# A change to a kernel

A Trainium2 kernel in raw Bass. Each change is traced through the code before it is run; then its result is given, and at the end why.

## The inputs

From the reference program:

~~~python
D_MODEL = 1024
BATCH = 1
SEQ = 256
DEPTH = 2
N_HEADS = 16
HEAD_DIM = D_MODEL // N_HEADS
N_KV_HEADS = 4
GROUP = N_HEADS // N_KV_HEADS
ROT_DIM = HEAD_DIM // 4
ROPE_THETA = 500000.0
WINDOW = 128
BLOCK = 128
CONV_WIDTH = D_MODEL
CONV_K = 3
D_FF = -(-8 * D_MODEL // (3 * 256)) * 256
Q_W = N_HEADS * HEAD_DIM
KV_W = N_KV_HEADS * HEAD_DIM
IN_COLS = Q_W + 2 * KV_W + 3 * CONV_WIDTH + 2 * D_MODEL
RMS_EPS = 1e-6
NEG_INF = -1e30
CHUNK = 64
N_A_LAYERS = DEPTH // 2
N_B_LAYERS = DEPTH - N_A_LAYERS
EPS = 1e-6
MA_HEADS = 8
MA_QK = 64
MA_V = D_MODEL // MA_HEADS
MA_CONV = 4
MA_QK_COLS = 2 * MA_HEADS * MA_QK
MA_PROJ = MA_QK_COLS + 2 * D_MODEL + 2 * MA_HEADS
SB_HEADS = 16
SB_DIM = D_MODEL // SB_HEADS
SB_BLOCK = 128
PEER_HEADS = 8
PEER_NKEYS = 128
PEER_EXPERTS = PEER_NKEYS * PEER_NKEYS
PEER_QDIM = 256
PEER_TOPK = 16
PEER_BLOCK = 128
_drawn_inputs = setup_inputs
def setup_inputs(seed=0):
    out = dict(first_inputs(seed))
    for name, value in second_inputs(seed + 1).items():
        if name != "x":
            out[name + "_2"] = value
    return out
def setup_inputs(seed=0):
    import zlib
    import numpy as np
    out = dict(_drawn_inputs(seed))
    spreads = {}
    factors = {'attn_sink': 8.0,
     'ada_b_2': 8.0,
     'norm_mix_g_2': 8.0,
     'norm_ffn_g_2': 8.0,
     'ma_hnorm_g_2': 8.0,
     'kv_ada_b_2': 8.0,
     'kv_norm_g_2': 8.0,
     'k_norm_g_2': 8.0,
     'sb_q_norm_g_2': 8.0}
    for name, (base, spread) in spreads.items():
        noise = np.random.default_rng([zlib.crc32(name.encode()), seed]).standard_normal(out[name].shape)
        drawn = base * np.exp(spread * noise) if base else spread * noise
        out[name] = __import__('jax').numpy.asarray(drawn.astype(out[name].dtype))
    for name, factor in factors.items():
        out[name] = (out[name] * factor).astype(out[name].dtype)
    return out
~~~

## The kernel

This version passes the check below. Parts that the changes do not touch are left out, as marked.

~~~python
import math
from contextlib import ExitStack
import numpy as np
import concourse.bass as bass
from concourse import mybir
F32 = mybir.dt.float32
F32R = mybir.dt.float32r
I32 = mybir.dt.int32
U32 = mybir.dt.uint32
ALU = mybir.AluOpType
ACT = mybir.ActivationFunctionType
AX = mybir.AxisListType
P = 128
D = 1024
SEQ = 256
NT = SEQ // P
KC = D // P
DEPTH = 2
# ... lines 19 to 26 left out
EPS = 1e-6
NEG = -1e30
R, B = 3, 4
COLS = 512
SLOTS_A = 36
Q_S, KV_S, CB_S, CC_S, CX_S, GA_S, GB_S = 0, 2, 3, 5, 7, 9, 11
CONVP_S, ATTNP_S, OUT_S, FFN_S, DOWN_S = 13, 15, 17, 19, 30
Q0, KV0, CB0, CC0, CX0, GA0, GB0 = 0, 1024, 1536, 2560, 3584, 4608, 5632
DOWN_PIECES = [(0, 8), (8, 8), (16, 6)]
HALVES = 2 * SLOTS_A
HI, LEAD = 4, 3
FFN_H, DOWN_H = 2 * FFN_S, 2 * DOWN_S
ROWS_BY = [[(t, half) for t in range(NT) for half in range(2)], [(t, half) for half in range(2) for t in range(NT)]]
ROOTS = "abs_reciprocal_sqrt_and_small"
# ... lines 41 to 44 left out
LSTM_HEADS, LSTM_QK, LSTM_V, LSTM_CONV = 8, 64, 128, 4
SB_HEADS, SB_DIM = 16, 64
PEER_HEADS, NKEYS, TOPK = 8, 128, 16
# ... lines 48 to 51 left out
PICKS = PEER_HEADS * TOPK
RING = 8
HALF_RING = RING // 2
PART = 2
# ... lines 56 to 92 left out
def build(nc, ins, out):
    ctx = ExitStack()
    with ctx:
        def sem(name):
            return ctx.enter_context(nc.semaphore(name))
        def psum(name):
            return ctx.enter_context(nc.psum_tensor(name, [P, 512], F32))
        def sb(name, shape, dt=F32, stack=ctx):
            return stack.enter_context(nc.sbuf_tensor(name, shape, dt))
        def twice(name, shape, stack=ctx):
# ... lines 103 to 108 left out
        xn = sb("xn", [P, NT, D], F32, normed)
        normed.close()
        flo_b = sb("flo_b", [P, KC, SEQ], F32R)
        hT, hT_r = twice("hT", [P, KC, SEQ])
# ... lines 113 to 117 left out
        rsb = sb("rsb", [P, 32])
# ... lines 119 to 122 left out
        ssm = sb("ssm", [P, NT, 2])
        rsm = sb("rsm", [P, NT])
        ms = sb("ms", [P, NT])
        junk = sb("junk", [P, D])
        rsv, rsa = sb("rsv", [P, 32]), sb("rsa", [P, 32])
        first = ExitStack()
        def sa(name, shape, dt=F32):
            return sb(name, shape, dt, first)
        post_gain = sa("rows", [P, 2, D])
        crow = sa("crow", [P, D])
# ... lines 133 to 138 left out
        def st(name, shape, dt=F32):
# ... lines 140 to 150 left out
        S = st("S", [P, 2, NT, SEQ])
# ... lines 152 to 160 left out
        sgb = st("sgb", [P, KC, SEQ])
# ... lines 162 to 164 left out
        hhi = sa("hhi", [P, KC, SEQ], F32R)
# ... lines 166 to 173 left out
            return upper_of(n).rearrange("p k n -> p (k n)").rearrange("p (k n) -> p k n", n=COLS // 2)
# ... lines 175 to 180 stand in the diff
            return sb(name, shape, dt, lstm)
        biglm = sl("biglm", [P, 3 * P])
        wg, wg_lo = twice("wg", [P, KC, 2 * LSTM_HEADS], lstm)
# ... lines 184 to 191 left out
        so = sl("so", [P, NT, D])
        numS = sl("numS", [P, LSTM_HEADS, NT, LSTM_V + 1])
        gi, gf, ge, gl, gb_, gg, gM, gm, gone = [sl(n, [LSTM_HEADS, SEQ]) for n in
                                                 ("gi", "gf", "ge", "gl", "gb_", "gg", "gM", "gm", "gone")]
        gcol = sl("gcol", [P, 4, LSTM_HEADS])
        Dt = sl("Dt", [P, 2, 3 * P])
        Pl = sl("Pl", [P, 2, 3 * P])
        dcol = sl("dcol", [P, LSTM_HEADS, NT])
        rcol = sl("rcol", [P, LSTM_HEADS * NT])
        lstm.close()
        def se(name, shape, dt=F32):
# ... lines 203 to 232 left out
        def sk(name, shape, dt=F32):
            return sb(name, shape, dt)
        after = sk("after", [P, P])
# ... lines 236 to 248 left out
        pr = [psum(f"pr{i}") for i in range(4)]
        psc, ppt, po = pr[0:2], pr[2], pr[3]
        w_in_slot = [sem(f"w_in_slot{i}") for i in range(B)]
# ... lines 252 to 254 left out
        cols_in, gain_in = sem("cols_in"), [sem("gain_in0"), sem("gain_in1")]
        cols_free, gain_free = sem("cols_free"), [sem("gain_free0"), sem("gain_free1")]
        pd_full, pd_free = sem("pd_full"), sem("pd_free")
        pa_full, pa_free = sem("pa_full"), sem("pa_free")
        x_ready = sem("x_ready")
        ss_ready = sem("ss_ready")
        xn_ready = sem("xn_ready")
        hT_ready, hT_upper = sem("hT_ready"), sem("hT_upper")
# ... lines 263 to 268 left out
        o_used = sem("o_used")
# ... lines 270 to 272 left out
        sig_ready = sem("sig_ready")
        yconv_ready = sem("yconv_ready")
        mix_ready = sem("mix_ready")
        row_full, row_read = sem("row_full"), sem("row_read")
        ssm_ready = sem("ssm_ready")
        silu_ready, silu_free = sem("silu_ready"), sem("silu_free")
        f_ready = sem("f_ready")
# ... lines 280 to 286 stand in the diff
        adab_in = sem("adab_in")
# ... lines 288 to 292 left out
        if_full, if_abs, if_log, if_sum, if_exp = sem("if_full"), sem("if_abs"), sem("if_log"), sem("if_sum"), sem("if_exp")
# ... lines 294 to 296 left out
        num_ready, so_ready, y_rows = sem("num_ready"), sem("so_ready"), sem("y_rows")
# ... lines 298 to 327 left out
        def weights_of(n):
            lo, hi = half_of(n, wring_r)
# ... lines 330 to 334 left out
        def place(j):
# ... lines 336 to 341 stand in the diff
            def load(l, i, parts):
                sp.wait_ge(w_free, l * SLOTS_A + i + 1)
                for dst, src in parts:
                    sp.dma_start(dst, src).then_inc(w_in_slot[i % R], 16)
            def cut(w, l, c0, n, k0=0, k=KC):
                v = w[bass.ds(l, 1), k0 * P:(k0 + k) * P, c0:c0 + n]
                return v.rearrange("a (k p) n -> p (a k) n", p=P)
            def params(l):
                sp.wait_ge(cols_free, l + 1)
                sp.dma_start(cols[:, :], ins["cols_a"][bass.ds(l, 1)].rearrange("a p n -> p (a n)")).then_inc(cols_in, 16)
                sp.dma_start(sinks[:, :], ins["attn_sink"][bass.ds(l, 1), :].partition_broadcast(P).rearrange("p a h -> p (a h)")).then_inc(cols_in, 16)
            def gain(l, n):
                sp.wait_ge(gain_free[n], l + 1)
                sp.dma_start(post_gain[:, n, :], ins[("g_post_mix", "g_post_ffn")[n]][bass.ds(l, 1), :]
                             .partition_broadcast(P).rearrange("p a h -> p (a h)")).then_inc(gain_in[n], 16)
# ... lines 357 to 414 left out
        def landed(i):
            n = 0
            for j in range(i + 1):
                if j % R == i % R:
                    n += 32 if FFN_S <= j < DOWN_S else 16
            return n
# ... lines 421 to 425 left out
        def _(pe):
# ... lines 427 to 443 left out
                        count[0] = 0
# ... lines 445 to 460 stand in the diff
            def seq_of(v):
                return (lambda k: v[:, :, k, :]) if v is x_hi else (lambda k: v[:, k, 0:SEQ])
            def tile_of(v, t):
                return (lambda k: v[:, t, k, :]) if v is x_hi else (lambda k: v[:, k, t * P:(t + 1) * P])
            def transposes(u, base, src, dst_full):
                ring, full, free = base
                pe.wait_ge(free, u + 1)
                return [nc.tensor.transpose(ring[:, i * P:(i + 1) * P], src(i), ident[:, :]) for i in range(4)][-1].then_inc(full, 1)
            with pe.Fori(0, DEPTH) as l:
                nd, na = [0], [0]
                def split(n):
                    pe.wait_ge(wlo_ready, l * HALVES + n + 1)
                def bank_d():
                    u = nd[0]
                    nd[0] += 1
                    pe.wait_ge(pd_free, l * D_UNITS + u + 1)
                    return pd[u % 2]
# ... lines 478 to 482 left out
                def norm_transposes(n, t):
                    pe.wait_ge(xn_ready, NT * (2 * l + n) + t + 1)
                    for j in range(2):
                        b = bank_d()
                        for i in range(4):
# ... lines 488 to 497 stand in the diff
                    norm_transposes(0, t)
                for i in (Q_S, Q_S + 1, KV_S):
                    banks = [bank_a(), bank_a()]
# ... lines 501 to 509 stand in the diff
                for n in range(2 * CB_S, 2 * CC_S):
                    col_unit(bank_a(), n, x_hi, x_lo, pa_full)
# ... lines 512 to 573 left out
                for j in range(KC // 2):
                    b = bank_a()
                    for i in range(4):
                        c, t = 2 * j + i // 2, i % 2
# ... lines 578 to 586 stand in the diff
                        for n in (2 * (OUT_S + half), 2 * (OUT_S + half) + 1):
                            if t == 0:
# ... lines 589 to 595 stand in the diff
                                half_done(n)
                def split_row_outputs():
                    for n in range(DOWN_H, HALVES):
# ... lines 599 to 604 left out
                        if n == DOWN_H:
                            pe.wait_ge(row_read, 4 * (2 * l + 1) + 4)
                        for t in range(NT):
                            cut = slice(t * P, (t + 1) * P)
                            for k in range(nk):
                                for q, (f, w) in enumerate(((fhi[:, k0 + k, cut], w_hi), (fhi[:, k0 + k, cut], w_lo), (flo(k0 + k)[:, cut], w_hi))):
                                    last = k0 + k == FC - 1 and q == 2
                                    m = mm(pr[2 * t + half][:, :], f, w[:, k, :], start=(k0 + k == 0 and q == 0), stop=last)
# ... lines 613 to 622 stand in the diff
                    for g in range(2):
# ... lines 624 to 630 left out
                for i in range(FFN_S, DOWN_S):
# ... lines 632 to 637 stand in the diff
                            m = split_products(banks[c], n, c)
                            if n % 2:
                                m.then_inc(pd_full, 1)
# ... lines 641 to 645 left out
            def bank_d():
                u = nd[0]
                nd[0] += 1
                pe.wait_ge(pd_free, u + 1)
                return pd[u % 2]
# ... lines 651 to 744 left out
                    key_bank(q, q4)
# ... lines 746 to 752 stand in the diff
                for c in range(2):
                    i = columns_product(b, m, c, seq_of(x_hi), seq_of(x_lo))
                i.then_inc(pd_full, 1)
                half_done(m)
            pe.wait_ge(wg_ready, 1)
# ... lines 758 to 763 left out
            for j in range(2, 4):
                banks = [bank_a(), bank_a()]
# ... lines 766 to 945 left out
        def _(act):
            act.sem_inc(pa_free, 2)
            def squares(e, t):
                act.wait_ge(x_ready, NT * e + t + 1)
                nc.scalar.activation(junk[:, :], x[:, t, :], ACT.Square, accum_out=ssx[:, t:t + 1])
                act.drain()
                nc.scalar.activation(rsx[:, t:t + 1], ssx[:, t:t + 1], ACT.Abs_reciprocal_sqrt, bias=EPS, scale=1.0 / D).then_inc(ss_ready, 1)
                act.drain()
# ... lines 954 to 966 stand in the diff
                na = [0]
# ... lines 968 to 972 left out
                def row_square(n, k):
                    t, half = ROWS_BY[n][k]
                    act.wait_ge(row_full, 4 * (2 * l + n) + k + 1)
                    nc.scalar.activation(junk[:, (half) * 512:(half + 1) * 512], pr[2 * t + half][:, :], ACT.Square,
                                         accum_out=ssm[:, t, half:half + 1])
                    act.drain()
                    if half == 0:
                        nc.scalar.activation(ms[:, t:t + 1], ssm[:, t, 0:1], ACT.Identity, bias=EPS, scale=1.0 / D)
                    else:
                        nc.scalar.activation(rsm[:, t:t + 1], ssm[:, t, 1:2], ACT.Abs_reciprocal_sqrt, bias=ms[:, t:t + 1],
                                             scale=1.0 / D).then_inc(ssm_ready, 1)
                    act.drain()
                def upper(n):
                    act.wait_ge(half_used, l * HALVES + n + 1)
                    i = n // 2
                    if n % 2 == 0:
                        act.wait_ge(w_in_slot[i % R], l * LANDED_LAYER[i % R] + landed(i))
                    cast_half(n)
                def tile_upper(n, t):
                    for j in range(2):
# ... lines 993 to 1000 stand in the diff
# ... lines 1001 to 1056 left out
                for u in range(FC):
                    if u % 2 == 0:
                        upper(FFN_H + u + LEAD)
                    act.wait_ge(pd_full, l * D_UNITS + 20 + u + 1)
                    act.wait_ge(silu_free, l * FC + u + 1)
                    nc.scalar.activation(silu[:, u % 2, :], pd[u % 2][:, 0:SEQ], ACT.Silu).then_inc(silu_ready, 1)
                    if u % 2:
                        upper(FFN_H + u + LEAD)
# ... lines 1065 to 1078 stand in the diff
                u = na[0]
# ... lines 1080 to 1130 left out
            def gelus(tt, k):
                while gated[0] < (tt * PICKS + k) // PART:
# ... lines 1133 to 1138 left out
                    for i in range(p, p + PART):
                        nc.scalar.activation(gel[:, i:i + 1], gel[:, i:i + 1], ACT.Copy,
                                             scale=wexp[:, g * PART // PICKS % NT, i // TOPK, i % TOPK:i % TOPK + 1])
                    act.drain()
                    for q in range(g * PART, (g + 1) * PART):
                        if q >= DIAGS:
                            act.wait_ge(rows_free, q - DIAGS + 1)
                        nc.scalar.activation(diag[:, q % DIAGS, :], ident[:, :], ACT.Copy, scale=gel[:, q % PICKS:q % PICKS + 1]).then_inc(diag_ready, 1)
            def upper(m):
                act.wait_ge(half_used, DEPTH * HALVES + m + 1)
# ... lines 1149 to 1154 stand in the diff
                act.wait_ge(pd_full, u + 1)
                for i in range(4):
                    c = 4 + i
                    nc.scalar.activation(hT[:, c, t * P:(t + 1) * P], pd[u % 2][:, i * P:(i + 1) * P], ACT.Identity,
                                         scale=modA[:, 0, c:c + 1], bias=adac[:, c:c + 1])
                act.drain().then_inc(hT_upper, 1)
                for j in (1, 0):
                    c, cut = slice(4 * j, 4 * j + 4), slice(t * P, (t + 1) * P)
# ... lines 1163 to 1169 stand in the diff
                upper(m)
# ... lines 1171 to 1177 left out
            def v_rows(j, t):
                nc.scalar.copy(vaug[:, t, 4 * j:4 * j + 4, 0:LSTM_V], take().rearrange("p (h v) -> p h v", v=LSTM_V)).then_inc(pa_free, 1)
# ... lines 1180 to 1185 left out
            upper(9)
# ... lines 1187 to 1198 stand in the diff
                    nc.scalar.activation(Dt[:, h % 2, :], Dt[:, h % 2, :], ACT.Exp, scale=-1.0).then_inc(d_ready, 1)
                if h:
# ... lines 1201 to 1208 left out
                    if p % 4 >= 2:
                        u, t = 8 + p // 4 * NT + p % NT, p % NT
                        act.wait_ge(pd_full, DEPTH * D_UNITS + u + 1)
# ... lines 1212 to 1218 stand in the diff
            act.drain().then_inc(grows_ready, 1)
            upper(15)
# ... lines 1221 to 1234 left out
            def second_layer(t):
                tile_squares(t, experts_done)
                cut = slice(t * P, (t + 1) * P)
# ... lines 1238 to 1290 left out
                second_layer(t)
# ... lines 1292 to 1298 stand in the diff
            pool.wait_ge(c_ready, 1)
            with pool.Fori(0, ADA_CHUNKS // 2) as i:
                for a in range(2):
                    pool.wait_ge(ada_free, 2 * i + a + 1)
                    pool.sem_inc(wait_seen, 1)
                    pool.dma_start(aring[:, a, :], ins["ada_rows"][bass.ds(2 * i + a, 1)].rearrange("a p n -> p (a n)")).then_inc(ada_in[a], 16)
# ... lines 1305 to 1318 left out
        def _(dve):
# ... lines 1320 to 1330 left out
            def rsqrt(y, total, n, eps=EPS):
                w = total.shape[1]
                v, a = rsv[:, 0:w], rsa[:, 0:w]
                y, total = y[:, 0:w], total[:, 0:w]
                nc.vector.tensor_scalar(v, total, 1.0 / n, eps, ALU.mult, ALU.add)
                dve.drain()
                nc.vector.tensor_scalar(a.bitcast(I32), v.bitcast(I32), 1, None, ALU.arith_shift_right)
                dve.drain()
                nc.vector.tensor_scalar(y.bitcast(I32), a.bitcast(I32), -1.0, float(0x5F3759DF), ALU.mult, ALU.add)
                dve.drain()
                for _ in range(3):
                    nc.vector.scalar_tensor_tensor(a, y, -0.5, y, ALU.mult, ALU.mult)
                    dve.drain()
                    nc.vector.tensor_tensor(a, a, v, ALU.mult)
                    dve.drain()
# ... lines 1346 to 1352 stand in the diff
                dve.drain()
                nc.vector.scalar_tensor_tensor(y, a, 1.5, y, ALU.add, ALU.mult)
                dve.drain()
            def normed_rows(e, t):
                dve.wait_ge(ss_ready, NT * e + t + 1)
                nc.vector.tensor_scalar(rsv[:, 0:1], ssx[:, t:t + 1], 1.0 / D, EPS, ALU.mult, ALU.add)
                refined(rsx[:, t:t + 1], rsv[:, 0:1])
                nc.vector.tensor_scalar(xn[:, t, :], x[:, t, :], rsx[:, t:t + 1], None, ALU.mult).then_inc(xn_ready, 1)
# ... lines 1361 to 1370 stand in the diff
                nada = [0]
                def modulation(n):
                    for _ in range(n):
                        j = nada[0]
                        nada[0] += 1
                        dve.wait_ge(ada_in[j % 2], 16 * (ADA_LAYER // 2) * l + 16 * (j // 2) + 16)
                        nc.vector.tensor_tensor_reduce(out=aring[:, j % 2, :], in0=aring[:, j % 2, :], in1=crow[:, :], scale=1.0, scalar=0.0,
                                                       op0=ALU.mult, op1=ALU.add, accum_out=adal[:, j:j + 1]).then_inc(ada_free, 1)
                def take():
                    u = nd[0]
                    nd[0] += 1
                    dve.wait_ge(pd_full, l * D_UNITS + u + 1)
                    return pd[u % 2]
# ... lines 1384 to 1390 stand in the diff
                        c, g = slice(4 * j, 4 * j + 4), (G_PRE, G_FFN)[n] + 4 * j
                        gb = cols[:, g:g + 4].unsqueeze(2).to_broadcast([P, 4, P])
# ... lines 1393 to 1415 stand in the diff
                nc.vector.memset(uT[:, :, 0:1], 0.0)
# ... lines 1417 to 1427 stand in the diff
                HK = HEADS + KV_HEADS
# ... lines 1429 to 1444 left out
                dve.drain()
# ... lines 1446 to 1451 stand in the diff
                    nc.vector.tensor_tensor(es[:, :, :], es[:, :, :], den[:, 4 * g:4 * g + 4, :], ALU.add)
# ... lines 1453 to 1502 left out
                for s in range(16):
# ... lines 1504 to 1514 left out
                        conv_split(s - 8)
# ... lines 1516 to 1521 stand in the diff
                        dve.sem_inc(es_sum, 1)
                n0 = 2 * CONVP_S + LEAD
                for j in range(4):
# ... lines 1525 to 1527 left out
                    v = sgb[:, 2 * j:2 * j + 2, :].rearrange("p c n -> p (c n)")
# ... lines 1529 to 1547 stand in the diff
                    if j == 0:
# ... lines 1549 to 1554 left out
                    nc.vector.tensor_tensor(v, v, w, ALU.add)
                    dve.drain()
# ... lines 1557 to 1576 stand in the diff
                for u in range(FC):
# ... lines 1578 to 1587 left out
                    nc.vector.tensor_tensor(flo(u), f, fhi[:, u, :], ALU.subtract).then_inc(f_ready, 1)
# ... lines 1589 to 1605 stand in the diff
                u = nd[0]
                nd[0] += 1
                dve.wait_ge(pd_full, u + 1)
# ... lines 1609 to 1614 left out
            for n in range(5):
                c = KV_ADA + KC if n == 4 else ((n // 2) * 6 + 3 * (n % 2) + 1) * KC
                g = N_KV if n == 4 else (N_MIX, N_FFN)[n % 2] + (n // 2) * KC
# ... lines 1618 to 1623 stand in the diff
            def gated_half(t, g, half):
                c = slice(half * 512, (half + 1) * 512)
                b = take()
                nc.vector.tensor_tensor(xn[:, t, c], b[:, :], grows[:, g, c], ALU.mult).then_inc(pd_free, 1)
            def gated_sum(t, done):
                dve.drain()
                nc.vector.tensor_tensor(x[:, t, :], x[:, t, :], xn[:, t, :], ALU.add).then_inc(done, 1)
# ... lines 1631 to 1669 left out
            for t in range(NT):
# ... lines 1671 to 1676 left out
                dve.sem_inc(pd_free, 1)
# ... lines 1678 to 1689 stand in the diff
            nc.vector.tensor_tensor(wg_lo[:, :, :], wg[:, :, :], wg_hi[:, :, :], ALU.subtract).then_inc(wg_ready, 1)
# ... lines 1691 to 1697 left out
            def lstm_conv(j):
                for k in range(LSTM_CONV):
                    for c in range(2):
                        cc = 2 * j + c
                        w = cols2[:, LCONV + LSTM_CONV * cc + k:LCONV + LSTM_CONV * cc + k + 1]
                        dst = qkT[:, cc, :] if k == LSTM_CONV - 1 else lcv[:, c, :]
                        if k == 0:
                            nc.vector.tensor_scalar(dst, preT[:, cc, 0:SEQ], w, None, ALU.mult)
                        else:
                            nc.vector.scalar_tensor_tensor(dst, preT[:, cc, k:k + SEQ], w, lcv[:, c, :], ALU.mult, ALU.add)
                    dve.drain()
                dve.sem_inc(qk_pre, 1)
# ... lines 1710 to 1723 left out
            dve.drain()
# ... lines 1725 to 1730 stand in the diff
            dve.drain()
            nc.vector.tensor_tensor_scan(gb_[:, :], gone[:, :], gf[:, :], 0.0, ALU.mult, ALU.add)
# ... lines 1733 to 1736 left out
            dve.drain()
# ... lines 1738 to 1748 stand in the diff
                dve.wait_ge(m_full, h + 1)
# ... lines 1750 to 1769 left out
            nc.vector.scalar_tensor_tensor(dcol[:, :, :], numS[:, :, :, LSTM_V], -1.0, numS[:, :, :, LSTM_V], ALU.mult, ALU.max)
# ... lines 1771 to 1791 stand in the diff
                    dve.wait_ge(y_split, 2 * t + half + 1)
                    for i in range(4):
                        c, cut = 4 * half + i, slice(t * P, (t + 1) * P)
# ... lines 1795 to 2024 left out
    arrays, ins = {}, {}
    for name, v in sent.items():
        arrays[f"in_{name}"] = np.ascontiguousarray(v)
        ins[name] = nc.dram_tensor(f"in_{name}", v.shape, mybir.dt.from_np(v.dtype), kind="ExternalInput").ap()
# ... lines 2029 to 2031 left out
~~~

## The check

Each version is built for the chip and then run in the instruction-level simulator with its race detector on. The run must end, and the outputs must be finite and agree with the reference within bounds. A version can fail by a data race, a semaphore race, a deadlock, NaN or inf, wrong values, a read of memory that it has not written, or a refusal by the build. The simulator fills memory that was never written with NaN and refuses most reads of bytes that still belong to an earlier tile.

## Change 1, to the kernel above

~~~diff
--- before.py
+++ after.py
@@ -175,6 +175,7 @@
         x_hi, x_lo = flo_b[:, :, :].rearrange("p k s -> p (k s)").rearrange("p (t k n) -> p t k n", k=KC, n=P), hT_r
         c_hi, c_lo, o_hi, o_lo, m_hi, m_lo = uT_r, cbT_r, qT_r, hT_r, x_hi, ccT_r
         orow = zrow[:, :, Q0:Q0 + HEADS * HD]
+        gain_rows = sgb[:, :, :].rearrange("p k s -> p (k s)").rearrange("p (t n) -> p t n", t=NT)
         grows = sb("grows", [P, 3, D])
         lstm = ExitStack()
         def sl(name, shape, dt=F32):
@@ -280,7 +281,7 @@
         whi_ready, wlo_ready, half_used = sem("whi_ready"), sem("wlo_ready"), sem("half_used")
         h_raw, h_hi, cc_free = sem("h_raw"), sem("h_hi"), sem("cc_free")
         o_split, wg_split, y_split = sem("o_split"), sem("wg_split"), sem("y_split")
-        wg_ready = sem("wg_ready")
+        wg_ready, den_ready, root_ready = sem("wg_ready"), sem("den_ready"), sem("root_ready")
         out_done = sem("out_done")
         c_in, c_ready = sem("c_in"), sem("c_ready")
         ada_in, ada_free, ada_ready = [sem("ada_in0"), sem("ada_in1")], sem("ada_free"), sem("ada_ready")
@@ -336,6 +337,7 @@
             return wring[:, place_of(j)]
         @block.sync
         def _(sp):
+            sp.dma_start(crow[:, :], ins["c_2"].partition_broadcast(P).rearrange("p a n -> p (a n)")).then_inc(c_in, 16)
             for t in range(NT):
                 sp.dma_start(x[:, t, :], ins["x"][0, t * P:(t + 1) * P, :]).then_inc(x_in, 16)
             sp.dma_start(ident[:, :], ins["c_ident"]).then_inc(ident_in, 16)
@@ -445,16 +447,18 @@
             def half_done(n):
                 owed_half[0] += 1
                 owed[0] += n % 2
-            def columns_product(b, n, c, hi, lo):
+            def columns_product(b, n, c, hi, lo, arrived=lambda k: None):
                 w_hi, w_lo = weights_of(n)
                 for k in range(KC):
+                    arrived(k)
                     for q, (w, h) in enumerate(((w_hi, hi), (w_hi, lo), (w_lo, hi))):
                         m = mm(b[:, c * SEQ:(c + 1) * SEQ], w[:, k, c * P:(c + 1) * P], h(k), start=(k == 0 and q == 0), stop=(k == KC - 1 and q == 2))
                 return m
-            def rows_product(b, n, hi, lo):
+            def rows_product(b, n, hi, lo, arrived=lambda k: None):
                 w_hi, w_lo = weights_of(n)
                 at = n % 2 * (COLS // 2)
                 for k in range(KC):
+                    arrived(k)
                     for q, (h, w) in enumerate(((hi, w_hi), (hi, w_lo), (lo, w_hi))):
                         m = mm(b[:, at:at + COLS // 2], h(k), w[:, k, :], start=(k == 0 and q == 0), stop=(k == KC - 1 and q == 2))
                 return m
@@ -488,10 +492,20 @@
                             c = 4 * j + i
                             m = nc.tensor.transpose(b[:, i * P:(i + 1) * P], xn[:, t, c * P:(c + 1) * P], ident[:, :])
                         m.then_inc(pd_full, 1)
-                def col_unit(b, n, hi, lo, full):
+                def pair_of(signal):
+                    def arrived(k):
+                        if k % 2 == 0:
+                            pe.wait_ge(signal, l * 4 + k // 2 + 1)
+                    return arrived
+                def half_tile(n, t):
+                    def arrived(k):
+                        if k % 4 == 0:
+                            pe.wait_ge(hT_ready, 8 * l + 4 * n + 2 * t + k // 4 + 1)
+                    return arrived
+                def col_unit(b, n, hi, lo, full, arrived=lambda k: None):
                     split(n)
                     for c in range(2):
-                        m = columns_product(b, n, c, seq_of(hi), seq_of(lo))
+                        m = columns_product(b, n, c, seq_of(hi), seq_of(lo), lambda k: arrived(k) if c == 0 else None)
                     m.then_inc(full, 1)
                     half_done(n)
                 for t in range(NT):
@@ -501,9 +515,8 @@
                     for n in (2 * i, 2 * i + 1):
                         split(n)
                         for t in range(NT):
-                            if n == 0:
-                                pe.wait_ge(hT_ready, NT * 2 * l + t + 1)
-                            m = rows_product(banks[t], n, tile_of(x_hi, t), tile_of(x_lo, t))
+                            arrived = half_tile(0, t) if n == 0 else lambda k: None
+                            m = rows_product(banks[t], n, tile_of(x_hi, t), tile_of(x_lo, t), arrived)
                             if n % 2:
                                 m.then_inc(pa_full, 1)
                         half_done(n)
@@ -578,9 +591,7 @@
                         m = nc.tensor.transpose(b[:, i * P:(i + 1) * P], orow[:, t, c * P:(c + 1) * P], ident[:, :])
                     m.then_inc(pa_full, 1)
                 for s in range(4):
-                    if s == 0:
-                        pe.wait_ge(o_used, l + 1)
-                    col_unit(bank_d(), 2 * ATTNP_S + s, o_hi, o_lo, pd_full)
+                    col_unit(bank_d(), 2 * ATTNP_S + s, o_hi, o_lo, pd_full, pair_of(o_used) if s == 0 else lambda k: None)
                 def row_outputs():
                     pe.wait_ge(row_read, 4 * (2 * l) + 4)
                     for t, half in ROWS_BY[0]:
@@ -589,7 +600,8 @@
                                 split(n)
                             elif n == FFN_H - 1:
                                 norm_transposes(1, 0)
-                            m = rows_product(pr[2 * t + half], n, tile_of(m_hi, t), tile_of(m_lo, t))
+                            arrived = pair_of(mix_ready) if t == 0 and n == 2 * OUT_S else lambda k: None
+                            m = rows_product(pr[2 * t + half], n, tile_of(m_hi, t), tile_of(m_lo, t), arrived)
                             if n % 2:
                                 m.then_inc(row_full, 1)
                             if t:
@@ -613,10 +625,8 @@
                             if last:
                                 m.then_inc(row_full, 1)
                         half_done(n)
-                pe.wait_ge(mix_ready, l + 1)
                 row_outputs()
                 norm_transposes(1, 1)
-                pe.wait_ge(hT_ready, NT * (2 * l + 2))
                 def split_products(b, n, c):
                     half = n % 2
                     w_hi, w_lo = weights_of(n)
@@ -632,6 +642,8 @@
                     banks = []
                     for n in (2 * i, 2 * i + 1):
                         split(n)
+                        if n < FFN_H + 2:
+                            pe.wait_ge(hT_ready, 8 * l + 4 + 2 + n % 2 + 1)
                         for c in range(2):
                             if n % 2 == 0:
                                 banks.append(bank_d())
@@ -746,7 +758,7 @@
             for t in range(NT):
                 pe.wait_ge(xn_ready, NT * 2 * DEPTH + t + 1)
                 tile_columns(bank_d, pd_full, xn[:, t])
-            pe.wait_ge(hT_ready, NT * (2 * DEPTH + 1))
+            pe.wait_ge(hT_ready, 8 * DEPTH + 2 * NT)
             for m in range(4):
                 split(m)
                 b = bank_d()
@@ -954,13 +966,6 @@
             def cast_half(n):
                 raw, hi = half_of(n, wring)
                 nc.scalar.copy(hi, raw).then_inc(whi_ready, 1)
-            nc.scalar.preload_act_table_set(ROOTS)
-            for t in range(NT):
-                squares(0, t)
-            for n in range(LEAD):
-                if n % 2 == 0:
-                    act.wait_ge(w_in_slot[n // 2], landed(n // 2))
-                cast_half(n)
             act.wait_ge(c_in, 16)
             nc.scalar.activation(crow[:, :], crow[:, :], ACT.Silu).then_inc(c_ready, 1)
             with act.Fori(0, DEPTH) as l:
@@ -993,8 +998,14 @@
                         c, cut = slice(4 * j, 4 * j + 4), slice(t * P, (t + 1) * P)
                         act.wait_ge(h_raw, 8 * l + 4 * n + 2 * t + j + 1)
                         nc.scalar.copy(hhi[:, c, cut] if n else x_hi[:, t, c, :], hT[:, c, cut]).then_inc(h_hi, 1)
+                nc.scalar.preload_act_table_set(ROOTS)
                 for t in range(NT):
-                    tile_upper(0, t)
+                    squares(2 * l, t)
+                tile_upper(0, 0)
+                upper(0)
+                tile_upper(0, 1)
+                for n in range(1, LEAD):
+                    upper(n)
                 for s in range(3):
                     upper(2 * s + LEAD)
                     upper(2 * s + LEAD + 1)
@@ -1065,14 +1076,8 @@
                 for n in range(DOWN_H + LEAD, HALVES):
                     upper(n)
                 nc.scalar.preload_act_table_set(ROOTS)
-                row_square(1, 0)
-                row_square(1, 1)
-                for n in range(HALVES, HALVES + LEAD):
-                    upper(n)
-                row_square(1, 2)
-                row_square(1, 3)
-                for t in range(NT):
-                    squares(2 * l + 2, t)
+                for k in range(4):
+                    row_square(1, k)
                 assert na[0] == A_UNITS
             na = [DEPTH * A_UNITS]
             def take():
@@ -1149,6 +1154,9 @@
                 if m % 2 == 0:
                     act.wait_ge(w_in_slot[m // 2 % R], landed_b(m // 2))
                 cast_half(m)
+            nc.scalar.preload_act_table_set(ROOTS)
+            for t in range(NT):
+                squares(2 * DEPTH, t)
             act.wait_ge(mod_ready, 1)
             for t in range(NT):
                 u = DEPTH * D_UNITS + 2 * t + 1
@@ -1163,7 +1171,10 @@
                     if j == 0:
                         act.wait_ge(h_raw, 8 * DEPTH + t + 1)
                     nc.scalar.copy(x_hi[:, t, c, :], hT[:, c, cut]).then_inc(h_hi, 1)
-            upper(3)
+                if t == 0:
+                    upper(0)
+            for m in range(1, 4):
+                upper(m)
             act.wait_ge(lstm_in, 64)
             nc.scalar.copy(wg_hi[:, :, :], wg[:, :, :]).then_inc(wg_split, 1)
             for m in range(4, 7):
@@ -1187,12 +1198,12 @@
             silu_columns(2)
             silu_columns(3)
             upper(10)
+            act.wait_ge(if_sum, 1)
+            nc.scalar.activation(gm[:, :], gm[:, :], ACT.Exp, scale=-1.0).then_inc(if_exp, 1)
             v_rows(1, 0)
             v_rows(1, 1)
             act.drain().then_inc(v_ready, 1)
             upper(11)
-            act.wait_ge(if_sum, 1)
-            nc.scalar.activation(gm[:, :], gm[:, :], ACT.Exp, scale=-1.0).then_inc(if_exp, 1)
             for h in range(LSTM_HEADS + 1):
                 if h < LSTM_HEADS:
                     act.wait_ge(d_pre, h + 1)
@@ -1212,7 +1223,10 @@
                         nc.scalar.copy(so[:, t, p // 4 * 512:(p // 4 + 1) * 512], pd[(DEPTH * D_UNITS + u) % 2][:, :]).then_inc(pd_free, 1)
                     if p in (2, 4, 6):
                         upper(11 + p // 2)
+            nc.scalar.preload_act_table_set(ROOTS)
             act.drain().then_inc(num_ready, 1)
+            act.wait_ge(den_ready, 1)
+            nc.scalar.activation(rcol[:, :], rsb[:, 0:LSTM_HEADS * NT], ACT.Abs_reciprocal_sqrt).then_inc(root_ready, 1)
             for t in range(NT):
                 nc.scalar.activation(so[:, t, :], so[:, t, :], ACT.Sigmoid).then_inc(so_ready, 1)
             gate_rows(0)
@@ -1292,7 +1306,7 @@
             gelus(3, PICKS)
         @block.gpsimd
         def _(pool):
-            pool.dma_start(crow[:, :], ins["c_2"].partition_broadcast(P).rearrange("p a n -> p (a n)")).then_inc(c_in, 16)
+            pool.wait_ge(w_in_slot[0], 16)
             pool.dma_start(mask8[:, :, :], ins["c_mask8"]).then_inc(const_in, 16)
             pool.dma_start(cs[:, :, :, :], ins["c_cs"]).then_inc(const_in, 16)
             pool.dma_start(adab[:, :], ins["ada_bias"]).then_inc(adab_in, 16)
@@ -1346,7 +1360,7 @@
                     nc.vector.scalar_tensor_tensor(y, a, 1.5, y, ALU.add, ALU.mult)
                     dve.drain()
             def refined(y, v):
-                a = rsa[:, 0:1]
+                a = rsa[:, 0:v.shape[1]]
                 nc.vector.scalar_tensor_tensor(a, y, -0.5, y, ALU.mult, ALU.mult)
                 dve.drain()
                 nc.vector.tensor_tensor(a, a, v, ALU.mult)
@@ -1361,10 +1375,6 @@
             def lower_half(n):
                 (raw, hi), (lo, _) = half_of(n, wring), half_of(n, wring_r)
                 nc.vector.tensor_tensor(lo, raw, hi, ALU.subtract).then_inc(wlo_ready, 1)
-            for t in range(NT):
-                normed_rows(0, t)
-            dve.wait_ge(whi_ready, 1)
-            lower_half(0)
             dve.sem_inc(ada_free, 2)
             with dve.Fori(0, DEPTH) as l:
                 nd = [0]
@@ -1384,7 +1394,7 @@
                 def lower(n):
                     dve.wait_ge(whi_ready, l * HALVES + n + 1)
                     lower_half(n)
-                def tile_split(n, t):
+                def tile_raw(n, t):
                     cut = slice(t * P, (t + 1) * P)
                     for j in range(2):
                         b = take()
@@ -1393,23 +1403,23 @@
                         nc.vector.tensor_tensor(hT[:, c, cut], b[:, :].rearrange("p (c n) -> p c n", c=4), gb, ALU.mult).then_inc(pd_free, 1)
                         dve.drain()
                         dve.sem_inc(h_raw, 1)
+                def tile_lower(n, t):
+                    cut = slice(t * P, (t + 1) * P)
                     for j in range(2):
                         c = slice(4 * j, 4 * j + 4)
                         dve.wait_ge(h_hi, 8 * l + 4 * n + 2 * t + j + 1)
                         nc.vector.tensor_tensor(hlo[:, c, cut] if n else x_lo[:, c, cut], hT[:, c, cut],
-                                                hhi[:, c, cut] if n else x_hi[:, t, c, :], ALU.subtract)
-                    dve.drain()
-                    dve.sem_inc(hT_ready, 1)
+                                                hhi[:, c, cut] if n else x_hi[:, t, c, :], ALU.subtract).then_inc(hT_ready, 1)
+                def gained(n, k):
+                    t, half = ROWS_BY[n][k]
+                    cut = slice(half * 512, (half + 1) * 512)
+                    dve.wait_ge(row_full, 4 * (2 * l + n) + k + 1)
+                    nc.vector.tensor_tensor(gain_rows[:, t, cut], pr[2 * t + half][:, :], post_gain[:, n, cut], ALU.mult).then_inc(row_read, 1)
                 def add_rows(n, t):
                     dve.wait_ge(ssm_ready, NT * (2 * l + n) + t + 1)
                     nc.vector.scalar_tensor_tensor(rsv[:, 0:1], ssm[:, t, 1:2], 1.0 / D, ms[:, t:t + 1], ALU.mult, ALU.add)
                     refined(rsm[:, t:t + 1], rsv[:, 0:1])
-                    for half in range(2):
-                        cut = slice(half * 512, (half + 1) * 512)
-                        nc.vector.scalar_tensor_tensor(xn[:, t, cut], pr[2 * t + half][:, :], rsm[:, t:t + 1],
-                                                       post_gain[:, n, cut], ALU.mult, ALU.mult).then_inc(row_read, 1)
-                    dve.drain()
-                    nc.vector.tensor_tensor(x[:, t, :], x[:, t, :], xn[:, t, :], ALU.add).then_inc(x_ready, 1)
+                    nc.vector.scalar_tensor_tensor(x[:, t, :], gain_rows[:, t, :], rsm[:, t:t + 1], x[:, t, :], ALU.mult, ALU.add).then_inc(x_ready, 1)
                     if t:
                         dve.drain()
                         dve.sem_inc(gain_free[n], 1)
@@ -1417,11 +1427,16 @@
                 nc.vector.memset(uT[:, :, SEQ + 1:SEQ + 2], 0.0)
                 dve.wait_ge(cols_in, 32 * l + 32)
                 for t in range(NT):
-                    tile_split(0, t)
+                    normed_rows(2 * l, t)
+                tile_raw(0, 0)
+                tile_lower(0, 0)
+                tile_raw(0, 1)
+                lower(0)
+                tile_lower(0, 1)
                 lower(1)
                 lower(2)
                 for n in range(LEAD, 2 * CB_S + 3):
-                    modulation(3 if n < 7 else 2)
+                    modulation(1)
                     lower(n)
                 dve.wait_ge(const_in, 32)
                 dve.wait_ge(qk_ready, 2 * l + 1)
@@ -1446,6 +1461,7 @@
                 dve.sem_inc(rope_done, 1)
                 for j in range(1, 5):
                     lower(2 * CB_S + 2 + j)
+                    modulation(1)
                 def values_out(g):
                     dve.wait_ge(o_full, l * HEADS + 4 * g + 4)
                     dve.wait_ge(es_ready, l * 4 + g + 1)
@@ -1516,6 +1532,8 @@
                     if s == 11:
                         dve.drain()
                         dve.sem_inc(yconv_ready, 1)
+                    if s < 4 or s >= 8:
+                        modulation(1)
                     if s % 4 == 3:
                         nc.vector.tensor_tensor(es[:, :, :], nm[:, s - 3:s + 1, :], sinks[:, s - 3:s + 1].unsqueeze(2).to_broadcast([P, 4, NT]), ALU.add)
                         dve.drain()
@@ -1529,19 +1547,21 @@
                     nc.vector.tensor_tensor(v, b[:, :], v, ALU.mult).then_inc(pd_free, 1)
                     if j == 0:
                         probs_out(HEADS - 1)
-                    lower(n0 + j)
+                    if j < 3:
+                        lower(n0 + j)
+                    if j == 0:
+                        modulation(1)
                     if j == 1:
                         values_out(3)
-                    else:
-                        modulation(1)
                 for j in range(4):
                     u = A_UNITS - 4 + j
                     dve.wait_ge(o_split, l * 4 + j + 1)
                     v = slice(2 * j, 2 * j + 2)
                     nc.vector.tensor_tensor(o_lo[:, v, :].rearrange("p c n -> p (c n)"), pa[u % 2][:, :],
                                             o_hi[:, v, :].rearrange("p c n -> p (c n)"), ALU.subtract).then_inc(pa_free, 1)
-                dve.drain()
-                dve.sem_inc(o_used, 1)
+                    dve.drain()
+                    dve.sem_inc(o_used, 1)
+                lower(n0 + 3)
                 lower(n0 + 4)
                 for j in range(4):
                     b = take()
@@ -1557,20 +1577,24 @@
                     tiles = [a.rearrange("p c (t n) -> p t c n", n=P) for a in (sga[:, c, :], m_lo[:, c, :])]
                     nc.vector.tensor_copy(m_hi[:, :, c, :], tiles[0])
                     dve.drain()
-                    nc.vector.tensor_tensor(tiles[1], tiles[0], m_hi[:, :, c, :], ALU.subtract)
-                    if j == 3:
-                        dve.drain()
-                        dve.sem_inc(mix_ready, 1)
+                    nc.vector.tensor_tensor(tiles[1], tiles[0], m_hi[:, :, c, :], ALU.subtract).then_inc(mix_ready, 1)
                     lower(n0 + 5 + j)
-                modulation(3)
+                dve.drain()
                 dve.wait_ge(gain_in[0], 16 * l + 16)
+                gained(0, 0)
+                modulation(1)
+                gained(0, 1)
                 add_rows(0, 0)
                 normed_rows(2 * l + 1, 0)
-                tile_split(1, 0)
+                gained(0, 2)
+                tile_raw(1, 0)
+                tile_lower(1, 0)
+                gained(0, 3)
                 add_rows(0, 1)
                 lower(FFN_H)
                 normed_rows(2 * l + 1, 1)
-                tile_split(1, 1)
+                tile_raw(1, 1)
+                tile_lower(1, 1)
                 lower(FFN_H + 1)
                 lower(FFN_H + 2)
                 dve.sem_inc(cols_free, 1)
@@ -1589,17 +1613,20 @@
                     if u % 2:
                         lower(FFN_H + u + LEAD)
                     modulation(1)
-                for n in range(DOWN_H + LEAD, HALVES + 1):
+                dve.wait_ge(gain_in[1], 16 * l + 16)
+                for n in range(DOWN_H + LEAD, HALVES):
                     lower(n)
-                    modulation(2 if n < DOWN_H + LEAD + 3 else 1 if n < HALVES else 0)
+                    modulation(1)
+                for k in range(2):
+                    gained(1, k)
+                modulation(1)
                 dve.wait_ge(adab_in, 16)
                 dve.drain()
                 nc.vector.tensor_tensor(adac[:, bass.ds(l * ADA_LAYER, ADA_LAYER)], adal[:, :], adab[:, bass.ds(l * ADA_LAYER, ADA_LAYER)], ALU.add)
-                dve.wait_ge(gain_in[1], 16 * l + 16)
                 for t in range(NT):
+                    gained(1, 2 + t)
+                    dve.drain()
                     add_rows(1, t)
-                for t in range(NT):
-                    normed_rows(2 * l + 2, t)
                 assert (nd[0], nada[0]) == (D_UNITS, ADA_LAYER), nada
             nd = [DEPTH * D_UNITS]
             def take():
@@ -1618,6 +1645,8 @@
                 nc.vector.scalar_tensor_tensor(modA[:, n, :], adac[:, c:c + KC], 1.0, cols2[:, g:g + KC], ALU.add, ALU.mult)
             dve.drain()
             dve.sem_inc(mod_ready, 1)
+            for t in range(NT):
+                normed_rows(2 * DEPTH, t)
             def lower(m):
                 dve.wait_ge(whi_ready, DEPTH * HALVES + m + 1)
                 lower_half(m)
@@ -1678,12 +1707,11 @@
                 dve.sem_inc(h_raw, 1)
                 dve.wait_ge(hT_upper, t + 1)
                 dve.sem_inc(pd_free, 1)
+            lower(0)
             for t in range(NT):
                 cut = slice(t * P, (t + 1) * P)
                 dve.wait_ge(h_hi, 8 * DEPTH + 2 * t + 2)
-                nc.vector.tensor_tensor(x_lo[:, :, cut], hT[:, :, cut], x_hi[:, t, :, :], ALU.subtract)
-                dve.drain()
-                dve.sem_inc(hT_ready, 1)
+                nc.vector.tensor_tensor(x_lo[:, :, cut], hT[:, :, cut], x_hi[:, t, :, :], ALU.subtract).then_inc(hT_ready, 2)
             for m in range(1, 4):
                 lower(m)
             dve.wait_ge(wg_split, 1)
@@ -1725,6 +1753,7 @@
             dve.sem_inc(if_abs, 1)
             lower(7)
             lstm_conv(2)
+            lstm_conv(3)
             lower(8)
             dve.wait_ge(if_log, 1)
             nc.vector.scalar_tensor_tensor(gf[:, :], gf[:, :], 0.0, gl[:, :], ALU.min, ALU.subtract)
@@ -1738,11 +1767,10 @@
             nc.vector.tensor_tensor(gm[:, :], gb_[:, :], gM[:, :], ALU.add)
             dve.drain()
             dve.sem_inc(if_sum, 1)
-            lstm_conv(3)
             for m in range(9, 12):
                 lower(m)
             dve.wait_ge(gcol_full, 1)
-            nc.vector.tensor_copy(gcol[:, :, :].rearrange("p a h -> p (a h)"), pr[1][:, 0:4 * LSTM_HEADS])
+            nc.vector.tensor_scalar(gcol[:, :, :].rearrange("p a h -> p (a h)"), pr[1][:, 0:4 * LSTM_HEADS], 1e18, None, ALU.min)
             dve.drain()
             dve.sem_inc(gcol_ready, 1)
             def decay(h):
@@ -1771,21 +1799,20 @@
             dve.drain()
             nc.vector.tensor_tensor(dcol[:, :, :], dcol[:, :, :], gcol[:, 2:4, :].rearrange("p t h -> p h t"), ALU.max)
             dve.drain()
-            nc.vector.reciprocal(dcol[:, :, :], dcol[:, :, :])
+            lower_by, total = dcol[:, :, :].rearrange("p h t -> p (h t)"), rsb[:, 0:LSTM_HEADS * NT]
+            nc.vector.scalar_tensor_tensor(lower_by, lower_by, EPS, lower_by, ALU.mult, ALU.mult)
             dve.drain()
-            ratio, squared = dcol[:, :, :].rearrange("p h t -> p (h t)"), rsb[:, 0:LSTM_HEADS * NT]
-            for _ in range(2):
-                nc.vector.tensor_tensor(squared, squared, ratio, ALU.mult)
-                dve.drain()
-            rsqrt(rcol[:, :], squared, LSTM_V)
-            nc.vector.tensor_tensor(ratio, ratio, rcol[:, :], ALU.mult)
+            nc.vector.scalar_tensor_tensor(total, total, 1.0 / LSTM_V, lower_by, ALU.mult, ALU.add)
             dve.drain()
+            dve.sem_inc(den_ready, 1)
+            dve.wait_ge(root_ready, 1)
+            refined(rcol[:, :], total)
             for t in range(NT):
-                nc.vector.tensor_tensor(xn[:, t, :].rearrange("p (h v) -> p h v", v=LSTM_V), numS[:, :, t, 0:LSTM_V],
-                                        dcol[:, :, t].unsqueeze(2).to_broadcast([P, LSTM_HEADS, LSTM_V]), ALU.mult)
-                dve.drain()
                 dve.wait_ge(so_ready, t + 1)
-                nc.vector.tensor_tensor(xn[:, t, :], xn[:, t, :], so[:, t, :], ALU.mult).then_inc(y_rows, 1)
+                for h in range(LSTM_HEADS):
+                    c, i = slice(h * LSTM_V, (h + 1) * LSTM_V), h * NT + t
+                    m = nc.vector.scalar_tensor_tensor(xn[:, t, c], numS[:, h, t, 0:LSTM_V], rcol[:, i:i + 1], so[:, t, c], ALU.mult, ALU.mult)
+                m.then_inc(y_rows, 1)
             for t in range(NT):
                 for half in range(2):
                     u = A_BANKS + 2 * t + half
~~~

### Trace

1. Hunks in order.
- `gain_rows`: a [P, 2, 1024] view of `sgb` (2048 fp32).
- New semaphores `den_ready`, `root_ready`.
- The `crow` load moves from the pool queue to SP; pool now waits `w_in_slot[0]` at 16.
- `arrived` callbacks put finer PE waits on `hT_ready`, `o_used` and `mix_ready`.
- Squares, normed rows and half 0 move into the loop body and into the tail.
- `tile_split` becomes `tile_raw` and `tile_lower`; `hT_ready` counts 8 per layer.
- `gained` reads `pr[2 * t + half]` into `gain_rows`; `add_rows` reads that instead of PSUM.
- `modulation` calls are redistributed.
- LSTM: `lstm_conv(3)` and the `gm` Exp move, `gcol` is clamped, and the denominator goes through an ACT root.

2. Do the modulations still meet the assert on `ADA_LAYER`? `CB_S` is 3, so the first loop is n = 3..8. Old: 4*3 + 2*2 = 16, then 3, 3, FC = 22, and 6 + 6 = 12, total 56. New: 6, then 4 from `range(1, 5)`, 12 from s (0..3 and 8..15), 1, 1, 22, 9 from n = 63..71, and 1, total 56. The counts agree.

3. Do the halves keep their order? Old: half 0 before the loop, then 1..72 per layer. New: 0..71 per layer, then `lower(0)` in the tail. On ACT: `upper(0)`, 1, 2, then 3..8 from s. At l = 1, `upper(0)` waits for `half_used` 73, the count that `upper(72)` used at l = 0. Tail half 0 falls at 144, and 144 % 4 = 0. The body of `landed_b` is left out.

4. `hT_ready`: `tile_lower` adds 1 per (n, t, j), so 8 per layer. `half_tile(0, t)` waits 8l + 2t + 1 at k = 0 and 8l + 2t + 2 at k = 4, matching j = 0 and 1. For the FFN, n = 38 waits 8l + 7 and n = 39 waits 8l + 8. The former covers chunks 0..3 of tile 1 and everything earlier in VectorE order, with each increment attached to its subtraction. The tail adds 2 twice on top of 16, and PE waits 8*2 + 4 = 20. The counts agree. `x_hi` is ordered by `h_hi`, which VectorE waits on before each increment.

5. `o_used` and `mix_ready` rise by 4 per layer, and `pair_of` waits l*4 + k//2 + 1. Pair j covers chunks 2j and 2j + 1, so k = 0 needs 1 and k = 6 needs 4. Is `lower(n0 + 3)`, half 32, too late? PE uses half 30 first at s = 0, and 32 only at s = 2; VectorE reaches 32 without needing half 30 consumed. The loop order closes this.

6. Layer start: can ACT and VectorE block each other? VectorE does raw tile 0, then waits `h_hi`; ACT does `tile_upper(0, 0)`, `upper(0)`, `tile_upper(0, 1)`; VectorE does raw tile 1 before `lower(0)`. Every producer stands before its consumer. At l = 1, `squares(2, t)` waits `x_ready` at 4 + t + 1, which `add_rows(1, t)` of layer 0 supplies. No cycle appears.

7. LSTM tail. `total` is sumsq/V + EPS*d*d, so its inverse root equals the old ratio times `rsqrt`. With d at 1e18, EPS*d*d is 1e30, finite. `rcol` index h*NT + t fits `p h t -> p (h t)`. ACT waits `den_ready` before reading `rsb`, VectorE waits `root_ready` before refining, and `refined` drains. Does the moved Exp block? `silu_columns(3)` needs `lstm_conv(3)`, now earlier on VectorE. The old conv stood behind `if_log`, so `if_log` must already precede that silu on ACT. This closes.

8. `gain_rows` contents: `gained` writes (0,0) and (0,1) before `add_rows(0, 0)`, and (1,0) and (1,1) before `add_rows(0, 1)`. For n = 1 the order is (0,0), (1,0), then (t,1) before each `add_rows(1, t)`. The drains inside `refined` separate the writes from the final read. The next ACT write of `sgb` follows `squares`, which waits `x_ready`. Whether the `st` region of `sgb` shares bytes with the FFN buffers depends on left-out lines. The position of `gain(l, 1)` in the SP queue is also left out; the `gain_in[1]` wait now precedes `lower(63)`.

9. PSUM rows: who reads `pr[2 * t + half]`, and when? ACT: `act.wait_ge(row_full, 4 * (2 * l + n) + k + 1)` and then a Square over `pr[2 * t + half][:, :]`. New VectorE code: `dve.wait_ge(row_full, 4 * (2 * l + n) + k + 1)` and then a `tensor_tensor` on the same `pr[2 * t + half][:, :]`. For l = 0, n = 0, k = 0 both waits are 1 and both read all 512 columns of `pr[0]`.

10. Does anything else order the two? The old `add_rows` waited `ssm_ready`, which ACT raises after the square of half 1, so VectorE read PSUM only once ACT had finished with the tile. In the new code that wait stands inside `add_rows`, after `gained(0, 0)` and `gained(0, 1)`. Before `gained(0, 0)` there is only a drain and `gain_in[0]`, neither tied to the ACT square. ACT likewise waits for nothing that `gained` raises; `row_read` goes to PE. The same holds for k = 1 and for the n = 1 rows.

11. Is an unordered read pair harmless? The Trainium skill's PSUM page says that ScalarE and VectorE may not access one bank and quadrant together, that reads against reads are included, and that readers then mostly get wrong data. Both operands here cover all four quadrants of one bank. One PE increment releases both engines, so overlap is likely wherever both already wait at `row_full`. This does not close.

12. Can PE overwrite `pr` while ACT still squares it, now that `row_read` no longer implies the square? The next write is the down projection. PE reaches it only after `hT_ready` 8l + 8, which follows `add_rows(0, 1)` and its `ssm_ready` wait. The next layer follows `xn_ready` in the same way. This closes.

13. Startup: `crow` is loaded first on SP and ACT waits `c_in` at 16. Pool waits for the first weight load, whose slot 0 gets one 16 from i = 0. No cycle shows.

14. Weighing: counts, arithmetic and the finer waits hold. The one unclosed fault is the read of `pr` by ScalarE and VectorE released by the same `row_full` count, with the old `ssm_ready` ordering gone. It would be met first at k = 0 of layer 0. The remaining doubt is whether the check reports two reads of one bank. The forecast is a PSUM bank conflict.

Verdict before the run: it fails with a data race (chance of passing: 42 in 100).

### Result

The version failed with a data race.

~~~text
PsumBankConflict: PSUM bank conflict (core 0): Activation READ(pr0) and the earlier DVE READ(pr0) both use PSUM bank 4, partitions 0-31, and nothing orders them: the earlier instruction is DVE instruction #295 and engine Activation is only synchronized with DVE instructions through #293.
Prior Instruction I-15673 : DVE TensorTensor wait:S[row_full]>=R[DVE_tmp_15670] out=[dt.float32@sgb_set:[[2048, 128], [1, 512]]] in=[dt.float32@pr0_set:[[512, 128], [1, 512]], dt.float32@rows_set:[[2048, 128], [1, 512]]] op=AluOpType.mult  update:S[row_read]++1
Current Instruction I-8776 : ACT Activation wait:S[row_full]>=R[Activation_tmp_8773] out=[dt.float32@junk_set:[[1024, 128], [1, 512]], dt.float32@ssm_set:[[4, 128], [1, 1]]] in=[dt.float32@pr0_set:[[512, 128], [1, 512]], 0, 1, 0] func=ActivationFunctionType.Square 
~~~

## Trying a fix

Steps 9 to 11 found it: ACT's Square I-8776 and DVE's `gained` TensorTensor I-15673 both read `pr0`, bank 4, after `row_full`, with nothing ordering them. Each `gained` needs its own square's completion; `gained(0, 2)` must follow `tile_lower(1, 0)`, where old `add_rows(0, 1)` waited.

~~~diff
--- before.py
+++ after.py
@@ -276,5 +276,5 @@
         mix_ready = sem("mix_ready")
         row_full, row_read = sem("row_full"), sem("row_read")
-        ssm_ready = sem("ssm_ready")
+        ssm_ready, row_squared = sem("ssm_ready"), sem("row_squared")
         silu_ready, silu_free = sem("silu_ready"), sem("silu_free")
         f_ready = sem("f_ready")
@@ -981,5 +981,5 @@
                     nc.scalar.activation(junk[:, (half) * 512:(half + 1) * 512], pr[2 * t + half][:, :], ACT.Square,
                                          accum_out=ssm[:, t, half:half + 1])
-                    act.drain()
+                    act.drain().then_inc(row_squared, 1)
                     if half == 0:
                         nc.scalar.activation(ms[:, t:t + 1], ssm[:, t, 0:1], ACT.Identity, bias=EPS, scale=1.0 / D)
@@ -1414,5 +1414,5 @@
                     t, half = ROWS_BY[n][k]
                     cut = slice(half * 512, (half + 1) * 512)
-                    dve.wait_ge(row_full, 4 * (2 * l + n) + k + 1)
+                    dve.wait_ge(row_squared, 4 * (2 * l + n) + k + 1)
                     nc.vector.tensor_tensor(gain_rows[:, t, cut], pr[2 * t + half][:, :], post_gain[:, n, cut], ALU.mult).then_inc(row_read, 1)
                 def add_rows(n, t):
@@ -1587,7 +1587,7 @@
                 add_rows(0, 0)
                 normed_rows(2 * l + 1, 0)
-                gained(0, 2)
                 tile_raw(1, 0)
                 tile_lower(1, 0)
+                gained(0, 2)
                 gained(0, 3)
                 add_rows(0, 1)
~~~

`row_squared` rises eight times per layer, matching `4 * (2 * l + n) + k + 1`, and ACT's own `row_full` wait orders PE's write before both reads. The early and late waits stand where the old `ssm_ready` waits closed, so no new cycle appears. The risks are one more semaphore, and a hidden second fault: `gain_rows` in `sgb` may share bytes with buffers of left-out lines. That leaves passing somewhat likelier than not. Chance of passing: 66 in 100.

The patched version passed the check.

The run confirms that the order on `pr` removes the conflict; it was not on a chip. Waiting on ACT's drain is a cure; the move gives up the early place of `gained(0, 2)`. "must follow `tile_lower(1, 0)`" is unproven: it guesses at ACT's order on left-out lines. "stand where the old" is false for `gained(1, 0)`, now before the `adac` sum.

## Why change 1 failed

The deciding rule, from the Trainium skill's PSUM page, is that ScalarE and VectorE may not be in one bank and quadrant at once, even if both only read. Before the change, `ssm_ready` kept the VectorE read behind both squares of the tile.

A chip can meet the fault too: the page measured such pairs of reads as an error with mostly wrong data (this kernel not run there).

The trace in hindsight. Steps 9 to 11 decided it and hold. Recounted: modulations 6 + 4 + 12 + 1 + 1 + 22 + 9 + 1 = 56, equal to the old total; `hT_ready` 8 per layer, tail target 20; halves 0 to 71 per layer. Step 3 left `landed_b` open, and step 8 left the `sgb` overlap and the position of `gain(l, 1)` open, all on left-out lines. The patched version changes only the row handshake and the place of `gained(0, 2)`, so under this check those doubts did not turn into failures. The trace's doubt whether the check reports two reads of one bank is settled: it does.

To carry over. When a PSUM read is moved ahead of a wait on another engine's result, check whether that wait was also what kept the two engines off one bank and quadrant; a shared "full" semaphore releases both readers at once, and two unordered reads there can collide.
